# A change to a kernel

A Trainium2 kernel in raw Bass. Each change is traced through the code before it is run; then its result is given, and at the end why.

## The inputs

From the reference program:

~~~python
D_MODEL = 2048
BATCH = 1
SEQ = 256
DEPTH = 1
CHUNK = 64
Q_BLOCK = 128
PLE_DIM = 256
FOX_HEADS = 8
FOX_HEAD_DIM = D_MODEL // 16
GLA_HEADS = 4
GLA_KEY_DIM = D_MODEL // 16
GLA_VAL_DIM = D_MODEL // 8
GLA_GATE_RANK = 16
GLA_GATE_TAU = 16.0
D_FF = ((8 * D_MODEL // 3 + 255) // 256) * 256
EPS = 1e-6
FOX_W = FOX_HEADS * FOX_HEAD_DIM
GLA_KW = GLA_HEADS * GLA_KEY_DIM
GLA_VW = GLA_HEADS * GLA_VAL_DIM
IN_SPLITS = (FOX_W, FOX_W, FOX_W, FOX_HEADS, GLA_KW, GLA_KW, GLA_VW, GLA_VW, GLA_GATE_RANK)
D_IN = sum(IN_SPLITS)
kernel_name = "hybrid_fox_gla_macaron_ple"
_drawn_inputs = setup_inputs
def setup_inputs(seed: int = 0) -> dict:
    key = jax.random.key(seed)
    ks = iter(jax.random.split(key, 32))
    f32 = jnp.float32
    def w(shape, fan_in):
        return jax.random.normal(next(ks), (DEPTH,) + shape, f32) * (fan_in ** -0.5)
    def gain(shape):
        return 1.0 + 0.05 * jax.random.normal(next(ks), shape, f32)
    def bias(shape, mean=0.0, std=0.01):
        return mean + std * jax.random.normal(next(ks), shape, f32)
    return {
        "x": jax.random.normal(next(ks), (BATCH, SEQ, D_MODEL), f32),
        "p": jax.random.normal(next(ks), (DEPTH, BATCH, SEQ, PLE_DIM), f32),
        "ffn1_norm": gain((DEPTH, D_MODEL)),
        "ffn1_w_gate": w((D_MODEL, D_FF), D_MODEL),
        "ffn1_w_up": w((D_MODEL, D_FF), D_MODEL),
        "ffn1_w_down": w((D_FF, D_MODEL), D_FF),
        "mix_norm": gain((DEPTH, D_MODEL)),
        "w_in": w((D_MODEL, D_IN), D_MODEL),
        "fox_forget_bias": bias((DEPTH, FOX_HEADS), mean=3.0, std=0.1),
        "gla_gate_up": w((GLA_GATE_RANK, GLA_KW), GLA_GATE_RANK),
        "gla_gate_bias": bias((DEPTH, GLA_KW)),
        "gla_head_norm": gain((DEPTH, GLA_VAL_DIM)),
        "w_branch_fox": w((FOX_W, D_MODEL), FOX_W),
        "w_branch_gla": w((GLA_VW, D_MODEL), GLA_VW),
        "w_merge_gate": w((D_MODEL, 2 * D_MODEL), D_MODEL),
        "b_merge_gate": bias((DEPTH, 2 * D_MODEL)),
        "w_out": w((D_MODEL, D_MODEL), D_MODEL),
        "ffn2_norm": gain((DEPTH, D_MODEL)),
        "ffn2_w_gate": w((D_MODEL, D_FF), D_MODEL),
        "ffn2_w_up": w((D_MODEL, D_FF), D_MODEL),
        "ffn2_w_down": w((D_FF, D_MODEL), D_FF),
        "ple_norm": gain((DEPTH, D_MODEL)),
        "w_ple_proj": w((PLE_DIM, D_MODEL), PLE_DIM),
        "w_ple_gate": w((D_MODEL, D_MODEL), D_MODEL),
        "final_norm": gain((D_MODEL,)),
    }
def setup_inputs(seed=0):
    import zlib
    import numpy as np
    out = dict(_drawn_inputs(seed))
    spreads = {}
    factors = {'fox_forget_bias': 43.144,
     'gla_gate_bias': 8.0,
     'gla_head_norm': 4.05,
     'b_merge_gate': 8.0,
     'ffn2_norm': 3.282,
     'ple_norm': 143.998}
    for name, (base, spread) in spreads.items():
        noise = np.random.default_rng([zlib.crc32(name.encode()), seed]).standard_normal(out[name].shape)
        drawn = base * np.exp(spread * noise) if base else spread * noise
        out[name] = __import__('jax').numpy.asarray(drawn.astype(out[name].dtype))
    for name, factor in factors.items():
        out[name] = (out[name] * factor).astype(out[name].dtype)
    return out
~~~

## The kernel

This version passes the check below. Parts that the changes do not touch are left out, as marked.

~~~python
from collections import namedtuple
from contextlib import ExitStack
import numpy as np
import concourse.bass as bass
from concourse import mybir
P = 128
F32 = mybir.dt.float32
F32R = mybir.dt.float32r
ALU = mybir.AluOpType
ACT = mybir.ActivationFunctionType
AX_X = mybir.AxisListType.X
TOK = 256
TT = TOK // P
D = 2048
KD = D // P
FF = 5632
PARTS = (4, 4, 3)
# ... lines 18 to 25 left out
CHUNK = 64
EPS = 1e-6
COLS = 512
BK = 2
RING = 4
NEG = -3.0e38
FQ, FK, FV, GQ, GK, GV, GR = 0, 8, 16, 24, 28, 32, 40
SLABS = 48
# ... lines 34 to 41 left out
US, HS = 3, 3
QUADS = 4
TALL = 5
HID = 16
FULL = 2
# ... lines 47 to 49 left out
def ffn_pairs():
    pairs, j = [], 0
    for part, ups in enumerate(PARTS):
        kt0 = 4 * sum(PARTS[:part])
# ... lines 54 to 57 left out
PAIR = ffn_pairs()
PAIRS = len(PAIR)
# ... lines 60 to 83 left out
def steps_early(stage, k):
    pair = PAIR[stage[0].pair]
# ... lines 86 to 88 left out
def padded(n):
    return -(-n // RING) * RING
PHASES = {
# ... lines 92 to 99 stand in the diff
    for name, (n, nb) in PHASES.items():
        block[name], group[name] = b, g
        b += n * nb if nb else padded(ffn_items(name)) + (FIRST_BLOCKS if name == "ffn1" else 0)
        g += n
    turn, t = {}, 0
    for name, n in TURNS.items():
        turn[name] = t
# ... lines 107 to 109 left out
def ring_order(stage_of_item, size, first):
    count = len(stage_of_item)
    skips = (size - 1 - first - (count - 1)) % size
    skip_at = [stage_of_item.index(i) for i in SKIP_STAGES[:skips]]
    order, at = [], first
# ... lines 115 to 121 left out
    counts, steps, stages, after = {"raw": [0] * TALL, "trio": [0] * US}, 0, {}, {}
    for name, first in FIRST.items():
# ... lines 124 to 130 left out
        slot, at, made, trio_of = 0, b0, [], {}
# ... lines 132 to 159 left out
        after[block[NEXT_OF[name]]] = (raw_free[0:2], split_after)
    return stages, after
def build(nc, x, x_turned, all_gains, p, ffn1_up, ffn1_w_down, w_in,
# ... lines 163 to 165 left out
    BLOCK, GROUP, TURN, END = starts()
# ... lines 167 to 173 left out
    def split_after(blk):
        first = blk - blk % RING
        return AFTER[first][1][blk % RING // 2] if first in AFTER else blk - RING + 1
    ADDED = {}
    for name, first in FIRST.items():
# ... lines 179 to 181 left out
    ROWS = {"down1": GROUP["ffn1"] + 2 * (PAIRS - 2), "out": GROUP["out"], "down2": GROUP["ffn2"] + 2 * (PAIRS - 2)}
# ... lines 183 to 186 left out
    def sum_number(name, pair, u):
        first = (US + sum(down_shared(part) for part in range(len(PARTS)))) * (name == "ffn2")
# ... lines 189 to 191 left out
    with ExitStack() as ctx:
        def sb(name, shape, dt=F32):
            return ctx.enter_context(nc.sbuf_tensor(name, shape, dt))
        def shared(*views):
            size, made = 0, []
            for name, shape, dt in views:
                with nc.sbuf_tensor(name, shape, dt) as made_one:
# ... lines 199 to 205 left out
        def sem(name):
            return ctx.enter_context(nc.semaphore(name))
# ... lines 208 to 210 left out
        x_hi, x_lo = x_both[:, 0:KD, :], x_both[:, KD:, :]
        slab_r, slab = shared(("slab_r", [P, SLABS, TOK], F32R), ("slab", [P, SLABS, TT, P], F32))
        gates, y_r, more1, more1_r = shared(("gates", [P, 8, TT, COLS], F32), ("y_r", [P, 2 * KD, TOK], F32R),
# ... lines 214 to 219 left out
        scratch = sb("scratch", [P, TT, COLS])
        ident = sb("ident", [P, P])
# ... lines 222 to 224 left out
        gains = sb("gains", [P, 4 * KD + 2])
# ... lines 226 to 272 left out
        hid_full = slab[:, 2 * HID + 4 * HS:2 * HID + 4 * HS + 4, :, :].rearrange("p (u a) b c -> p u a (b c)", u=FULL)
# ... lines 274 to 277 left out
        warm = scratch[:, 0, :]
        log_a = gates[:, 7, :, :]
        thin_flat = gates[:, 6, :, :].rearrange("p t c -> p (t c)")
        thin_raw = thin_flat[:, 0:KD * THIN].rearrange("p (k c) -> p k c", k=KD)
        thin_w = y_r[:, 0:8, :].rearrange("p a (b c) -> p (a b) c", c=P)
        gate_up = gates[0:RANK + 1, 5, 0, :]
        down_t = gates[0:32, 5, 1, 0:TOK]
        embedding = ple_room[:, 0:4, :, :]
# ... lines 286 to 295 stand in the diff
        trio_full = [sem(f"trio_full{i}") for i in range(US)]
        steps_made, parts_copied, combined = sem("steps_made"), sem("parts_copied"), sem("combined")
        half_done = sem("half_done")
# ... lines 299 to 303 left out
        read_out = sem("read_out")
        turned = sem("turned")
        turned_hi = sem("turned_hi")
        turned_lo = sem("turned_lo")
# ... lines 308 to 345 left out
        def _(sp):
            def slot_free(blk):
                first = blk - blk % RING
                if first in AFTER:
                    sp.wait_ge(multiplied, AFTER[first][0][blk % RING // 2])
# ... lines 351 to 357 left out
            def feed_forward(name, w_up, w_down):
                if name == "ffn1":
                    sp.dma_start(raw[:, 0, 0, :], w_up[0, 0, :, 0, :]).then_inc(first_raw, 16)
                    sp.dma_start(raw[:, 0, 1, :], w_up[0, 0, :, 2, :]).then_inc(raw_full[0], 32)
                    for j in range(1, FIRST_BLOCKS):
# ... lines 363 to 370 left out
                        if j % 2 == 0 and 6 <= j < 14:
                            c = (j - 6) // 2
                            columns = slice(COLS * c, COLS * (c + 1))
                            sp.dma_start(h[:, :, columns], x_tm[:, :, columns]).then_inc(x_full[c], 16)
                for stage in STAGES[name]:
                    for it in stage:
# ... lines 377 to 384 left out
                        if pair.kind == "up":
                            source = w_up[pair.n, it.unit]
                            first, second = source[:, 0:2, :], source[:, 2:4, :]
                        else:
                            r = (pair.kt0 + BK * it.unit) * P
                            columns = slice(2 * COLS * pair.n, 2 * COLS * (pair.n + 1))
                            source = w_down[0, r:r + BK * P, columns].rearrange("(k p) c -> p k c", p=P)
                            first, second = [w_down[0, r + k * P:r + (k + 1) * P, columns]
# ... lines 393 to 426 left out
            def store(t, c):
                columns = slice(COLS * c, COLS * (c + 1))
# ... lines 429 to 438 left out
        def _(pool):
# ... lines 440 to 478 left out
            def load_bias(g):
                if g >= 2:
                    pool.wait_ge(read_out, GROUP["merge"] + g - 1)
# ... lines 482 to 522 left out
            pool.dma_start(p_tm, p[0, 0].rearrange("(t p) c -> p t c", p=P)).then_inc(tail_full, 16)
            pool.wait_ge(multiplied, BLOCK["ple"])
# ... lines 525 to 531 left out
        def _(act):
# ... lines 533 to 537 left out
            def split(blk, slot, full):
                act.wait_ge(raw_full[slot], 32 * full)
                if not isinstance(blk, int) or blk >= RING:
                    act.wait_ge(multiplied, split_after(blk) if isinstance(blk, int) else blk - RING + 1)
                nc.scalar.activation(w_hi[:, slot, :, :], raw[:, slot, :, :], ACT.Copy).then_inc(hi_split, 1)
            def splits(blk, j0, j1, full=None):
                for j in range(j0, j1):
                    if full is None:
# ... lines 546 to 561 stand in the diff
                if t == TT - 1:
                    made.then_inc(sumsq_done, 1)
            def square(c):
                for t in range(TT):
                    square_tile(c, t)
            def silu(after, name, pair):
                act.wait_ge(multiplied, after)
                banks = banks_of(name, pair)
                if UP_TURN[name] + 2 * PAIR[pair].n > TURNS["x"]:
                    act.wait_ge(turned, UP_TURN[name] + 2 * PAIR[pair].n - TURNS["x"])
# ... lines 572 to 588 left out
            def copy_parts(name, pair):
# ... lines 590 to 593 left out
                banks = banks_of(name, pair)
# ... lines 595 to 597 left out
                nc.scalar.activation(m5_copy, banks[2][:, :], ACT.Copy).then_inc(parts_copied, 1)
            split_sums_so_far = [0]
            def split_sums(name, pair, u):
                n = sum_number(name, pair, u)
                act.wait_ge(sums_made, n + 1)
                nc.scalar.activation(sums_of(pair, u)[0], m1_copy.rearrange("p (s c) -> p s c", s=4), ACT.Copy).then_inc(sums_hi, 1)
                split_sums_so_far[0] = n + 1
            def turn_hidden(name, pair):
# ... lines 606 to 615 stand in the diff
                    for k, it in enumerate(stage):
                        split_item(name, it)
                        if k == 0 and shared_units(name, i):
                            copy_parts(name, i)
                        if k == 1 and i > 0 and PAIR[i - 1].kind == "up":
# ... lines 621 to 627 left out
                        if k == turned_at(stage) and i > 0 and PAIR[i - 1].kind == "up":
# ... lines 629 to 631 left out
                        if i + 1 in LAST_UP and k == sum_made_at(i) + 4 and shared_units(name, i + 2) == HS:
                            split_sums(name, i + 2, 1)
                        if i in LAST_UP and k == 3:
# ... lines 635 to 641 stand in the diff
            def turn_rows(name, c, hi, gain):
                act.wait_ge(read_out, ROWS[name] + c + 1)
# ... lines 644 to 650 stand in the diff
                    made.then_inc(turned_hi, 1)
                return made
            act.dma_start(x_t[:, 0:BK, :], x_turned[:, 0:BK, :]).then_inc(x_t_full[0], 16)
            act.dma_start(gains[:], all_gains).then_inc(gains_full, 16)
            act.wait_ge(warm_ready, 1)
            nc.scalar.activation(row_inv[:, 0:1], warm[:, 0:1], ACT.Copy)
            b = BLOCK["ffn1"]
            act.wait_ge(first_raw, 16)
            nc.scalar.activation(w_hi[:, 0, 0, :], raw[:, 0, 0, :], ACT.Copy).then_inc(first_hi, 1)
# ... lines 660 to 663 left out
            nc.scalar.activation(w_hi[:, 0, 1, :], raw[:, 0, 1, :], ACT.Copy).then_inc(hi_split, 1)
# ... lines 665 to 683 left out
            def project_out(after, bank, slab0, func=ACT.Copy):
# ... lines 685 to 689 left out
                last.then_inc(read_out, 1)
# ... lines 691 to 708 left out
            nc.scalar.activation(thin_w[:, :, THIN_FOX:THIN_FOX + HEADS], thin_raw[:, :, 0:HEADS], ACT.Copy).then_inc(thin_hi_done, 1)
# ... lines 710 to 716 left out
            nc.scalar.activation(thin_rows[:], fox_bank[0][:, 0:TOK], ACT.Copy).then_inc(thin_copied, 1)
# ... lines 718 to 727 left out
            nc.scalar.activation(thin_rows[0:HEADS, :], fox_bank[0][0:HEADS, 0:TOK], ACT.Copy, scale=-1.0).then_inc(cum_copied, 1)
# ... lines 729 to 741 left out
            nc.scalar.activation(decay[:], turn_bank[0][:, 0:4 * GH], ACT.Exp, scale=1.0 / TAU).then_inc(suffix_exp, 1)
            splits(start, 7, 8)
            def fox_qk_copy(head):
                act.wait_ge(fox_turned, head + 1)
                nc.scalar.activation(qk_t[:, 0:TOK], fox_bank[0][:, 0:TOK], ACT.Copy, scale=DH ** -0.5)
                nc.scalar.activation(qk_t[:, TOK:], fox_bank[0][:, TOK:], ACT.Copy).then_inc(fox_qk, 1)
# ... lines 748 to 753 left out
            def fox_probs_copy(head):
                act.wait_ge(fox_probs_turned, head + 1)
                nc.scalar.activation(probs_t[:], fox_bank[0][:, 0:3 * P], ACT.Copy).then_inc(fox_probs_t, 1)
            def fox_result(head):
                act.wait_ge(fox_mixed, head + 1)
                nc.scalar.activation(slab_r[:, FQ + head, :], fox_bank[1][:, 0:TOK], ACT.Copy).then_inc(fox_y_hi, 1)
# ... lines 760 to 799 left out
                fox_exponentials(g)
            def gate_sigmoid(n):
                nc.scalar.activation(gates[:, n, :, :], gates[:, n, :, :], ACT.Sigmoid).then_inc(sigmoid_done, 1)
# ... lines 803 to 809 stand in the diff
                splits(start, 0, 2)
                if c == 0:
                    fox_probs_copy(7)
                    gla_square(3)
                splits(start, 2, 4)
                if c == 0:
                    fox_result(7)
                    act.wait_ge(read_out, GROUP["merge"] + 8)
# ... lines 818 to 841 left out
            def ple_gate(c):
                _, _, first, banks = next(x for x in PLE_GROUPS if x[:2] == ("G", c))
                if c > 0:
                    act.wait_ge(gained, TT * c)
                act.wait_ge(multiplied, BLOCK["ple"] + first + 8)
# ... lines 847 to 849 left out
            def ple_embedding(c):
                _, _, first, banks = next(x for x in PLE_GROUPS if x[:2] == ("E", c))
                act.wait_ge(multiplied, BLOCK["ple"] + first + 1)
# ... lines 853 to 902 left out
            act.dma_start(out_tm[:, 1, 0:COLS], h[:, 1, 0:COLS]).then_inc(stored, 16)
            act.wait_ge(out_ready_dve, 3 * TT)
            act.dma_start(out_tm[:, 1, COLS:2 * COLS], h[:, 1, COLS:2 * COLS]).then_inc(stored, 16)
        @block.vector
        def _(dve):
# ... lines 908 to 912 left out
            def split(blk, slot):
                dve.wait_ge(hi_split, blk + 1)
                nc.vector.tensor_tensor(w_lo[:, slot, :, :], raw[:, slot, :, :], w_hi[:, slot, :, :].bitcast(F32),
                                        ALU.subtract).then_inc(lo_split, 1)
# ... lines 917 to 934 stand in the diff
                nc.vector.tensor_scalar(meansq[:], meansq[:], 1.0 / D, EPS, ALU.mult, ALU.add).then_inc(meansq_done, 1)
            silus = [0]
            def hidden_out(name, pair):
                banks = banks_of(name, pair)
                for ct in range(2):
                    silus[0] += 1
                    dve.wait_ge(silu_done, silus[0])
                    for t in range(TT):
                        part = scratch[:, t, ct * TOK:(ct + 1) * TOK]
                        last = nc.vector.scalar_tensor_tensor(out=part, in0=banks[2 * ct + t][:, TOK:], scalar=rstd[:, t:t + 1],
                                                              in1=part, op0=ALU.mult, op1=ALU.mult)
                    last.then_inc(read_out, 1)
            def turn_hidden(name, pair):
# ... lines 948 to 956 stand in the diff
                for of, to in zip(raw_parts(name, it), lo_parts(name, it)):
                    n = of.shape[1]
                    last = nc.vector.tensor_tensor(to, of, hi_quad(name, it.quad)[:, at:at + n, :].bitcast(F32), ALU.subtract)
                    at += n
                last.then_inc(lo_split, item_counts(name, it))
            def make_steps(name, it):
# ... lines 963 to 970 left out
                nc.vector.tensor_tensor(t4, w21, q[:, 3, :], ALU.subtract).then_inc(steps_made, 1)
# ... lines 972 to 980 left out
            def make_sums(name, pair, u, hi=None, lo=None):
                if last_added[0] > 0:
                    dve.wait_ge(combined, last_added[0])
                if PAIR[pair].kind == "down":
                    first_up = sum(PARTS[:PAIR[pair].part])
                    dve.wait_ge(turned_lo, UP_TURN[name] + 2 * first_up + u + 1)
# ... lines 987 to 996 left out
                nc.vector.tensor_tensor(to[:, 3, :], a12, to[:, 1, :], ALU.subtract).then_inc(sums_made, 1)
                dve.wait_ge(sums_made, sum_number(name, pair, u) + 1)
            def split_sums(name, pair, u):
# ... lines 1000 to 1002 left out
                nc.vector.tensor_tensor(to_lo, m1_copy.rearrange("p (s c) -> p s c", s=4), to_hi.bitcast(F32),
                                        ALU.subtract).then_inc(sums_lo, 1)
                dve.wait_ge(sums_lo, n + 1)
            def add_rows(c, banks, factor):
                for t in range(TT):
                    rows = h[:, t, COLS * c:COLS * (c + 1)]
                    last = nc.vector.scalar_tensor_tensor(out=rows, in0=banks[t][:, :], scalar=factor,
                                                          in1=rows, op0=ALU.mult, op1=ALU.add)
                last.then_inc(read_out, 1)
            def rows_out(c, after, factor):
                dve.wait_ge(multiplied, after)
# ... lines 1014 to 1020 stand in the diff
                    for k, it in enumerate(stage):
                        if k + 1 < len(stage) and stage[k + 1].kind == "A" and not steps_early(stage, k + 1):
                            make_steps(name, stage[k + 1])
# ... lines 1024 to 1050 left out
                        if i in LAST_UP and k == 2:
                            u = shared_units(name, i + 1) - 1
                            make_sums(name, i + 1, u, slab_r[:, 0:HID, :], slab_r[:, HID:2 * HID, :])
                        if i + 1 in LAST_UP and k == sum_made_at(i) + 4 and shared_units(name, i + 2) == HS:
                            split_sums(name, i + 2, 1)
                        if i in LAST_UP and k == 3:
# ... lines 1057 to 1063 stand in the diff
                dve.wait_ge(half_done, 1 if name == "ffn1" else 2)
                add_rows(2, banks_of(name, PAIRS - 1)[0:2], 0.5)
            def x_part(kt):
                return nc.vector.scalar_tensor_tensor(out=x_lo[:, kt, :], in0=x_t[:, kt, :], scalar=gains[:, kt:kt + 1],
                                                      in1=x_hi[:, kt, :].bitcast(F32), op0=ALU.mult, op1=ALU.subtract)
# ... lines 1069 to 1078 left out
            dve.wait_ge(turned_hi, 1)
            x_part(1).then_inc(turned_lo, 1)
            for j in range(1, FIRST_BLOCKS):
                if j % 2 == 0:
                    unit = j // 2
                    dve.wait_ge(turned_hi, unit + 1)
                    x_part(BK * unit)
                    x_part(BK * unit + 1).then_inc(turned_lo, 1)
# ... lines 1087 to 1104 left out
            nc.vector.tensor_tensor(thin_w[:, :, fox_lo], thin_raw[:, :, 0:HEADS], thin_w[:, :, fox_columns].bitcast(F32),
                                    ALU.subtract).then_inc(thin_lo_done, 1)
# ... lines 1107 to 1124 left out
            nc.vector.scalar_tensor_tensor(out=log_f[:], in0=z, scalar=0.0, in1=thin_e[:],
                                           op0=ALU.min, op1=ALU.subtract).then_inc(log_f_done, 1)
            splits(start, 3, 5)
            dve.wait_ge(down_turned, 1)
            nc.vector.tensor_copy(down_t[0:RANK, :], fox_bank[1][0:RANK, 2 * P:2 * P + TOK]).then_inc(down_ready, 1)
# ... lines 1130 to 1164 left out
            def fox_result(head):
                dve.wait_ge(fox_y_hi, head + 1)
                nc.vector.tensor_tensor(slab_r[:, FK + head, :], fox_bank[1][:, 0:TOK],
                                        slab_r[:, FQ + head, :].bitcast(F32), ALU.subtract).then_inc(fox_y_lo, 1)
# ... lines 1169 to 1185 left out
            def gla_mean(n):
                dve.wait_ge(gla_squares, n + 1)
                nc.vector.tensor_scalar(gla_meansq[:], gla_sumsq[:], 1.0 / DV, EPS, ALU.mult, ALU.add).then_inc(gla_means, 1)
# ... lines 1189 to 1230 left out
            def branch_a_out(c, after):
# ... lines 1232 to 1235 left out
                last.then_inc(read_out, 1)
            def branch_b_out(c, after):
                dve.wait_ge(multiplied, after)
                dve.wait_ge(sigmoid_done, 2 * c + 2)
                for t in range(TT):
                    last = nc.vector.tensor_tensor(gates[:, 4 + c, t, :], acc[2 + t][:, :], gates[:, 4 + c, t, :], ALU.mult)
                after_own(last)
                nc.vector.tensor_tensor(gates[:, c, :, :], gates[:, c, :, :], gates[:, 4 + c, :, :], ALU.add).then_inc(read_out, 1)
# ... lines 1244 to 1250 stand in the diff
                splits(start, 0, 2)
                if c == 0:
                    gla_mean(3)
# ... lines 1254 to 1290 left out
            def ple_out(c):
                dve.wait_ge(embedded, c + 1)
                columns = slice(COLS * c, COLS * (c + 1))
# ... lines 1294 to 1316 left out
            nc.vector.tensor_scalar(meansq[:], meansq[:], 1.0 / D, EPS, ALU.mult, ALU.add).then_inc(means_begun, 1)
            dve.wait_ge(means_begun, 1)
            for t in range(TT):
                rows = h[:, t, 3 * COLS:]
                dve.wait_ge(sigmoid_done, 8 + TT * 3 + t + 1)
                after_own(nc.vector.tensor_tensor(scratch[:, t, :], embedding[:, 3, t, :], scratch[:, t, :], ALU.mult))
                nc.vector.tensor_tensor(rows, rows, scratch[:, t, :], ALU.add).then_inc(final_rows, 1)
                dve.wait_ge(final_rows, t + 1)
                nc.vector.tensor_tensor(embedding[:, 3, t, :], rows, final_gain[:, 3 * COLS:], ALU.mult).then_inc(gained, 1)
# ... lines 1326 to 1328 left out
                for c in (2, 3, 1):
                    nc.vector.tensor_scalar(h[:, t, COLS * c:COLS * (c + 1)], embedding[:, c, t, :], rstd[:, t:t + 1],
                                            None, ALU.mult).then_inc(out_ready_dve, 1)
        @block.tensor
        def _(pe):
            def blocks(blk, bank, hi, lo, j0, j1, nb, slot0=None, tiles=None, banks=None):
                for j in range(j0, j1):
# ... lines 1336 to 1339 left out
                    for k in range(BK):
                        kt = BK * j + k
                        for t in range(TT):
                            tok = slice(t * P, (t + 1) * P)
                            to = (banks or acc[bank:bank + TT])[t][:, :]
                            nc.tensor.matmul(to, hi(kt)[:, tok], w_hi[:, slot, k, :], start=kt == 0, stop=False)
                            nc.tensor.matmul(to, hi(kt)[:, tok], w_lo[:, slot, k, :], start=False, stop=False)
                            last = nc.tensor.matmul(to, lo(kt)[:, tok], w_hi[:, slot, k, :], start=False,
                                                    stop=kt == BK * nb - 1)
                    last.then_inc(multiplied, 1)
            def bank_free(group):
# ... lines 1351 to 1377 stand in the diff
                nc.tensor.matmul(to, x, w_rest, start=False, stop=False, skip_group_check=primed)
                return nc.tensor.matmul(to, x_rest, w, start=False, stop=stop, skip_group_check=primed)
            def plain_part(name, it, ct, hi, lo, primed):
                banks, whole, rest = banks_of(name, it.pair), hi_quad(name, it.quad), lo_parts(name, it)[0]
                for k in range(BK):
                    for t in range(TT):
                        tok, kt = slice(t * P, (t + 1) * P), BK * it.unit + k
                        last = product(banks[2 * ct + t][:, :], hi(kt)[:, tok], lo(kt)[:, tok], whole[:, 2 * k + ct, :],
# ... lines 1386 to 1388 left out
            def shared_products(name, it, hi, lo):
                banks, whole = banks_of(name, it.pair), hi_quad(name, it.quad)
                rest = [part[:, n, :] for part in lo_parts(name, it) for n in range(part.shape[1])]
                first, second = BK * it.unit, BK * it.unit + 1
# ... lines 1393 to 1405 left out
            def tiles_of(first_turn):
                return lambda j: pe.wait_ge(turned_lo, first_turn + j + 1)
            hidden_of = of(slab_r, slab_r, 0, HID)
            def feed_forward(name, x_pair, first_rows=None, p_turn=False):
                down_turn = "down" + name[-1]
                for n, stage in enumerate(STAGES[name]):
# ... lines 1412 to 1416 left out
                    for k, it in enumerate(stage):
                        operand = x_pair if PAIR[it.pair].kind == "up" else hidden_of
                        pe.wait_ge(lo_split, it.at + 1)
                        if it.kind == "A":
                            if it.unit == 0 and i > 0:
                                pe.wait_ge(read_out, GROUP[name] + 2 * i)
                                if hidden_turned:
                                    pe.wait_ge(turned_lo, hidden_turned)
# ... lines 1425 to 1428 left out
                        if it.kind == "S":
                            if PAIR[i].kind == "down" and hidden_turned and it.unit >= PAIR[i].units - 2:
                                pe.wait_ge(turned_lo, hidden_turned)
# ... lines 1432 to 1440 left out
                            for ct in range(2):
                                if name == "ffn2" and n == 0 and k == 0:
                                    pe.wait_ge(read_out, GROUP[name] - 1 + ct)
                                if name == "ffn2" and n == 0 and ct == 0:
                                    pe.wait_ge(turned_lo, TURN["out"] + it.unit + 1)
                                last = plain_part(name, it, ct, *operand, primed)
# ... lines 1447 to 1449 left out
                        if k == 2 and hidden_turned:
                            turn_hidden(name, i - 1)
                        if i == PAIRS - 1 and k == 1:
# ... lines 1453 to 1459 stand in the diff
                turn_rows(down_turn, 2)
            x_of = of(x_hi, x_lo)
            def first_tiles(kt, hi, w):
                for t in range(TT):
                    made = nc.tensor.matmul(acc[t][:, :], hi[:, kt, t * P:(t + 1) * P], w[:, 0, kt, :],
                                            start=kt == 0 and hi is x_hi and w is w_hi, stop=False)
# ... lines 1466 to 1476 left out
            pe.wait_ge(turned_hi, 1)
# ... lines 1478 to 1480 left out
            pe.wait_ge(turned_lo, 1)
            first_tiles(1, x_lo, w_hi).then_inc(multiplied, 1)
            for j in range(1, FIRST_BLOCKS):
                unit, ct = j // 2, j % 2
                pe.wait_ge(turned_lo, unit + 1)
                pe.wait_ge(lo_split, j + 1)
                for k in range(BK):
                    for t in range(TT):
                        tok, kt = slice(t * P, (t + 1) * P), BK * unit + k
# ... lines 1490 to 1518 left out
            for t in range(TT):
                to, rows = fox_bank[1][:, t * P:t * P + P // 2], thin_rows[:, t * P:(t + 1) * P]
# ... lines 1521 to 1595 left out
            def gla_products(n):
# ... lines 1597 to 1603 left out
                for hh in range(2):
                    hd = 2 * pair + hh
                    for half in range(2):
                        rows = slice(half * CHUNK, (half + 1) * CHUNK)
# ... lines 1608 to 1610 left out
            def gla_read_states(n):
                t = n % 2
                pe.wait_ge(gla_state, 2 * n + 2)
                for hh in range(2):
                    for half in range(2):
                        rows = slice(half * CHUNK, (half + 1) * CHUNK)
# ... lines 1617 to 1630 left out
            for g in range(8):
                start, bank = b + 8 * g, 2 * (g % 2)
# ... lines 1633 to 1648 left out
                blocks(start, bank, *x_of, 6, 8, 8)
                fox_mix(g)
            b, g0 = BLOCK["branch"], GROUP["branch"]
            fox_of, gla_of = of(slab_r, slab_r, FQ, FK), of(slab_r, slab_r, GR, GV)
            def turn_merged(c):
# ... lines 1654 to 1660 stand in the diff
                tiles = (lambda j: pe.wait_ge(fox_y_lo, 2 * j + 2)) if c == 0 else None
                blocks(start, 0, *fox_of, 0, 2, 4, tiles=tiles)
                if c == 0:
# ... lines 1664 to 1674 left out
            for c in range(4):
                start, bank = b + 8 * c, 2 * (c % 2)
# ... lines 1677 to 1684 left out
                blocks(start, bank, *x_of, 3, 8, 8, tiles=tiles)
            y_of = of(y_r, y_r, 0, KD)
            feed_forward("ffn2", y_of, first_rows=lambda: turn_rows("out", 3), p_turn=True)
            p_of = of(p_hi, p_lo)
            for kind, c, first, banks in PLE_GROUPS:
                start, at = BLOCK["ple"] + first, ple_banks[banks]
                if kind == "E":
# ... lines 1692 to 1704 stand in the diff
                    blocks(start, 0, *y_of, 0, 8 if c < 3 else 4, 8, tiles=tiles_of(TURN["down2"]) if c == 0 else None,
                           banks=at)
            for t in range(TT):
                tok = slice(t * P, (t + 1) * P)
                for blk in range(END - RING, END):
                    pe.wait_ge(lo_split, blk + 1)
                    for k in range(BK):
                        kt, slot = KD - BK * (END - blk) + k, blk % RING
# ... lines 1713 to 1721 left out
def laid_out(inputs):
# ... lines 1723 to 1727 left out
    half = COLS // 2
    for ffn in ("ffn1", "ffn2"):
        both = np.stack([given[f"{ffn}_w_gate"][0].reshape(UNITS, BK, P, -1, 2, half),
                         given[f"{ffn}_w_up"][0].reshape(UNITS, BK, P, -1, 2, half)], axis=5)
# ... lines 1732 to 1748 left out
~~~

## The check

Each version is built for the chip and then run in the instruction-level simulator with its race detector on. The run must end, and the outputs must be finite and agree with the reference within bounds. A version can fail by a data race, a semaphore race, a deadlock, NaN or inf, wrong values, a read of memory that it has not written, or a refusal by the build. The simulator fills memory that was never written with NaN and refuses most reads of bytes that still belong to an earlier tile.

## Change 1, to the kernel above

~~~diff
--- before.py
+++ after.py
@@ -92,8 +92,8 @@
     "ffn1": (2 * PAIRS, None), "project": (12, 8), "merge": (8, 8), "branch": (8, 4), "out": (4, 8),
     "ffn2": (2 * PAIRS, None), "ple": (4, 9),
 }
-PLE_GROUPS = (("E", 0, 0, "acc0"), ("E", 1, 1, "fox"), ("G", 0, 2, "acc2"), ("E", 2, 10, "fox"),
-              ("G", 1, 11, "acc0"), ("E", 3, 19, "fox"), ("G", 2, 20, "acc2"), ("G", 3, 28, "acc0"))
+PLE_GROUPS = (("E", 0, 0, "acc0"), ("E", 1, 1, "acc2"), ("G", 0, 2, "acc0"), ("E", 2, 10, "acc2"),
+              ("G", 1, 11, "fox"), ("E", 3, 19, "acc2"), ("G", 2, 20, "acc0"), ("G", 3, 28, "fox"))
 TURNS = {"x": 8, "up1": 22, "down1": 8, "branch": 8, "out": 8, "up2": 22, "p": 1, "down2": 8}
 def starts():
     block, group, b, g = {}, {}, 0, 0
@@ -286,10 +286,18 @@
         final_gain = ple_room[:, 4:6, :, :].rearrange("p g t c -> p (g t c)")
         p_tm = slab[:, 12:14, :, :].rearrange("p a b c -> p (a b c)").rearrange("p (t c) -> p t c", t=TT)
         p_hi, p_lo = slab_r[:, 14:16, :], slab_r[:, 28:30, :]
-        acc = [ctx.enter_context(nc.psum_tensor(f"acc{i}", [P, COLS], F32)) for i in range(4)]
-        turn_bank = [ctx.enter_context(nc.psum_tensor(f"turn{i}", [P, COLS], F32)) for i in range(2)]
-        fox_bank = [ctx.enter_context(nc.psum_tensor(f"fox{i}", [P, COLS], F32)) for i in range(2)]
+        x_set = ctx.enter_context(nc.psum_tensor("acc", [P, 4, COLS], F32))
+        y_set = ctx.enter_context(nc.psum_tensor("turn", [P, 4, COLS], F32))
+        acc = [x_set[:, i, :] for i in range(4)]
+        turn_bank, fox_bank = [y_set[:, i, :] for i in range(2)], [y_set[:, 2 + i, :] for i in range(2)]
         x_banks, y_banks = acc, [*turn_bank, *fox_bank]
+        HALF = P // 2
+        def in_halves(ap):
+            return ap.rearrange("p (n h c) -> p h n c", h=2, c=HALF)
+        def turned_halves(banks, first, count):
+            return banks[:, :, HALF * first:HALF * (first + count)].rearrange("p h (n c) -> p h n c", c=HALF)
+        def set_of(name, pair):
+            return x_set if banks_of(name, pair) is x_banks else y_set
         def banks_of(name, pair):
             return x_banks if pair % 2 == 0 else y_banks
         tall_full = [sem(f"tall_full{i}") for i in range(TALL)]
@@ -546,16 +554,15 @@
                         split(blk + j, (blk + j) % RING, filled(blk + j))
                     else:
                         split(blk + j, j % RING, full + j // RING)
-            def turn_gained(t, hi, kt, gain):
+            def turn_gained(t, n, hi, kt, gain):
                 act.wait_ge(turned, t + 1 - TURNS["x"])
                 for k in range(2):
-                    last = nc.scalar.activation(hi[:, kt + k, :], turn_bank[t % 2][:, k * TOK:(k + 1) * TOK],
+                    last = nc.scalar.activation(in_halves(hi[:, kt + k, :]), turned_halves(y_set[:, 2 * n:2 * n + 2, :], 2 * k, 2),
                                                 ACT.Copy, scale=gains[:, gain + kt + k:gain + kt + k + 1])
                 last.then_inc(turned_hi, 1)
-            def turn_plain(t, bank, out_ap):
+            def turn_plain(t, n, out_ap):
                 act.wait_ge(turned, t + 1 - TURNS["x"])
-                nc.scalar.activation(out_ap, turn_bank[bank][:, :].rearrange("p (k c) -> p k c", k=2), ACT.Copy)\
-                    .then_inc(turned_hi, 1)
+                nc.scalar.activation(in_halves(out_ap.rearrange("p k c -> p (k c)")), turned_halves(y_set[:, 2 * n:2 * n + 2, :], 0, 4), ACT.Copy).then_inc(turned_hi, 1)
             def square_tile(c, t):
                 made = nc.scalar.activation(scratch[:, t, :], h[:, t, COLS * c:COLS * (c + 1)], ACT.Square,
                                             accum_out=sumsq[:, t, c:c + 1])
@@ -606,10 +613,10 @@
                 for ct in range(2):
                     t = UP_TURN[name] + 2 * PAIR[pair].n + ct
                     act.wait_ge(turned, t + 1 - TURNS["x"])
-                    kt, bank = PAIR[pair].kt0 + 2 * ct, banks_of(name, pair)[2 * ct][:, :].rearrange("p (k c) -> p k c", k=2)
+                    kt, halves = PAIR[pair].kt0 + 2 * ct, turned_halves(set_of(name, pair)[:, 2 * ct:2 * ct + 2, :], 0, 4)
                     if kt < BK * FULL:
-                        nc.scalar.activation(hid_full[:, kt // BK, :, :], bank, ACT.Copy)
-                    nc.scalar.activation(slab_r[:, kt:kt + 2, :], bank, ACT.Copy).then_inc(turned_hi, 1)
+                        nc.scalar.activation(in_halves(hid_full[:, kt // BK, :, :].rearrange("p k c -> p (k c)")), halves, ACT.Copy)
+                    nc.scalar.activation(in_halves(slab_r[:, kt:kt + 2, :].rearrange("p k c -> p (k c)")), halves, ACT.Copy).then_inc(turned_hi, 1)
             def feed_forward(name, normed, hi, gain, rows=None, p_turn=False):
                 for n, stage in enumerate(STAGES[name]):
                     i = FIRST[name] + n
@@ -635,7 +642,7 @@
                             split_sums(name, i + 1, shared_units(name, i + 1) - 1)
                         if i == PAIRS - 1 and k == 3:
                             if p_turn:
-                                turn_plain(TURN["p"], TURN["p"] % 2, p_hi)
+                                turn_plain(TURN["p"], 0, p_hi)
                             turn_rows("down" + name[-1], 0, hi, gain)
                         if i == PAIRS - 1 and k == 5:
                             turn_rows("down" + name[-1], 1, hi, gain)
@@ -644,7 +651,7 @@
                 act.wait_ge(sumsq_done, 4 * {"down1": 1, "out": 2, "down2": 3}[name] + c)
                 square(c)
                 for k in range(2):
-                    turn_gained(TURN[name] + 2 * c + k, hi, 4 * c + 2 * k, gain)
+                    turn_gained(TURN[name] + 2 * c + k, k, hi, 4 * c + 2 * k, gain)
             def x_part(kt):
                 made = nc.scalar.activation(x_hi[:, kt, :], x_t[:, kt, :], ACT.Copy, scale=gains[:, kt:kt + 1])
                 if kt % BK == BK - 1:
@@ -803,7 +810,7 @@
             def turn_merged(c):
                 for k in range(2):
                     t = TURN["branch"] + 2 * c + k
-                    turn_plain(t, t % 2, x_hi[:, 4 * c + 2 * k:4 * c + 2 * k + 2, :])
+                    turn_plain(t, k, x_hi[:, 4 * c + 2 * k:4 * c + 2 * k + 2, :])
             b = BLOCK["branch"]
             for c in range(4):
                 start = b + 8 * c
@@ -917,18 +924,22 @@
             def splits(blk, j0, j1, slot0=None):
                 for j in range(j0, j1):
                     split(blk + j, (blk + j) % RING if slot0 is None else (slot0 + j) % RING)
-            def turn_gained(t, hi, lo, kt, gain):
+            def turn_gained(t, n, hi, lo, kt, gain):
                 dve.wait_ge(turned_hi, t + 1)
                 for k in range(2):
-                    last = nc.vector.scalar_tensor_tensor(
-                        out=lo[:, kt + k, :], in0=turn_bank[t % 2][:, k * TOK:(k + 1) * TOK],
-                        scalar=gains[:, gain + kt + k:gain + kt + k + 1], in1=hi[:, kt + k, :].bitcast(F32),
-                        op0=ALU.mult, op1=ALU.subtract)
+                    for tok in range(TT):
+                        tokens = slice(tok * P, (tok + 1) * P)
+                        last = nc.vector.scalar_tensor_tensor(
+                            out=lo[:, kt + k, tokens].rearrange("p (h c) -> p h c", h=2),
+                            in0=y_set[:, 2 * n:2 * n + 2, HALF * (2 * k + tok):HALF * (2 * k + tok + 1)],
+                            scalar=gains[:, gain + kt + k:gain + kt + k + 1],
+                            in1=hi[:, kt + k, tokens].bitcast(F32).rearrange("p (h c) -> p h c", h=2),
+                            op0=ALU.mult, op1=ALU.subtract)
                 last.then_inc(turned_lo, 1)
-            def turn_plain(t, bank, hi_ap, lo_ap):
+            def turn_plain(t, n, hi_ap, lo_ap):
                 dve.wait_ge(turned_hi, t + 1)
-                nc.vector.tensor_tensor(lo_ap, turn_bank[bank][:, :].rearrange("p (k c) -> p k c", k=2),
-                                        hi_ap.bitcast(F32), ALU.subtract).then_inc(turned_lo, 1)
+                nc.vector.tensor_tensor(in_halves(lo_ap.rearrange("p k c -> p (k c)")), turned_halves(y_set[:, 2 * n:2 * n + 2, :], 0, 4),
+                                        in_halves(hi_ap.bitcast(F32).rearrange("p k c -> p (k c)")), ALU.subtract).then_inc(turned_lo, 1)
             def mean_square(n):
                 dve.wait_ge(sumsq_done, 4 * n + 4)
                 after_own(nc.vector.tensor_reduce(meansq[:], sumsq[:], AX_X, ALU.add))
@@ -948,9 +959,10 @@
                 for ct in range(2):
                     t, kt = UP_TURN[name] + 2 * PAIR[pair].n + ct, PAIR[pair].kt0 + 2 * ct
                     dve.wait_ge(turned_hi, t + 1)
-                    nc.vector.tensor_tensor(slab_r[:, HID + kt:HID + kt + 2, :],
-                                            banks_of(name, pair)[2 * ct][:, :].rearrange("p (k c) -> p k c", k=2),
-                                            slab_r[:, kt:kt + 2, :].bitcast(F32), ALU.subtract).then_inc(turned_lo, 1)
+                    nc.vector.tensor_tensor(in_halves(slab_r[:, HID + kt:HID + kt + 2, :].rearrange("p k c -> p (k c)")),
+                                            turned_halves(set_of(name, pair)[:, 2 * ct:2 * ct + 2, :], 0, 4),
+                                            in_halves(slab_r[:, kt:kt + 2, :].bitcast(F32).rearrange("p k c -> p (k c)")),
+                                            ALU.subtract).then_inc(turned_lo, 1)
             def split_item(name, it):
                 dve.wait_ge(hi_split, it.at + 1)
                 at = 0
@@ -1014,7 +1026,7 @@
                 add_rows(c, acc[2 * (c % 2):2 * (c % 2) + 2], factor)
             def turn_rows(name, c, hi, lo, gain):
                 for k in range(2):
-                    turn_gained(TURN[name] + 2 * c + k, hi, lo, 4 * c + 2 * k, gain)
+                    turn_gained(TURN[name] + 2 * c + k, k, hi, lo, 4 * c + 2 * k, gain)
             def feed_forward(name, hi, lo, next_hi, next_lo, gain, first_rows=None, later_rows=None, p_turn=False):
                 for n, stage in enumerate(STAGES[name]):
                     i = FIRST[name] + n
@@ -1057,7 +1069,7 @@
                             split_sums(name, i + 1, shared_units(name, i + 1) - 1)
                         if i == PAIRS - 1 and k == 3:
                             if p_turn:
-                                turn_plain(TURN["p"], TURN["p"] % 2, p_hi, p_lo)
+                                turn_plain(TURN["p"], 0, p_hi, p_lo)
                             turn_rows("down" + name[-1], 0, next_hi, next_lo, gain)
                         if i == PAIRS - 1 and k == 5:
                             turn_rows("down" + name[-1], 1, next_hi, next_lo, gain)
@@ -1244,7 +1256,7 @@
             def turn_merged(c):
                 for k in range(2):
                     t, kt = TURN["branch"] + 2 * c + k, 4 * c + 2 * k
-                    turn_plain(t, t % 2, x_hi[:, kt:kt + 2, :], x_lo[:, kt:kt + 2, :])
+                    turn_plain(t, k, x_hi[:, kt:kt + 2, :], x_lo[:, kt:kt + 2, :])
             b = BLOCK["branch"]
             for c in range(4):
                 start = b + 8 * c
@@ -1351,27 +1363,29 @@
                 pe.wait_ge(read_out, group - 1)
             def of(hi_tensor, lo_tensor, hi0=0, lo0=0):
                 return (lambda kt: hi_tensor[:, hi0 + kt, :]), (lambda kt: lo_tensor[:, lo0 + kt, :])
-            def turn(t, bank, tile):
-                if not isinstance(t, int) or t >= 2:
-                    pe.wait_ge(turned_lo, t - 1)
+            def turn_tiles(banks, n, tile):
+                for tok in range(TT):
+                    for half in range(2):
+                        rows = slice(half * HALF, (half + 1) * HALF)
+                        last = nc.tensor.transpose(banks[:, half, HALF * (2 * n + tok):HALF * (2 * n + tok + 1)],
+                                                   tile(tok)[rows], ident[rows, rows])
+                return last
+            def turn(t, n, tile):
+                pe.wait_ge(turned_lo, t if t == TURN["down2"] else t - 1)
                 for k in range(2):
-                    for tok in range(TT):
-                        at = k * TOK + tok * P
-                        last = nc.tensor.transpose(turn_bank[bank][:, at:at + P], tile(k, tok), ident[:])
+                    last = turn_tiles(y_set[:, 2 * n:2 * n + 2, :], k, lambda tok: tile(k, tok))
                 last.then_inc(turned, 1)
             def turn_rows(name, c):
                 pe.wait_ge(read_out, ROWS[name] + c + 1)
                 for n in range(2):
                     t = TURN[name] + 2 * c + n
-                    turn(t, t % 2, lambda k, tok: h[:, tok, (4 * c + 2 * n + k) * P:(4 * c + 2 * n + k + 1) * P])
+                    turn(t, n, lambda k, tok: h[:, tok, (4 * c + 2 * n + k) * P:(4 * c + 2 * n + k + 1) * P])
             def turn_hidden(name, pair):
                 pe.wait_ge(read_out, GROUP[name] + 2 * pair + 2)
                 for ct in range(2):
                     for k in range(2):
-                        for tok in range(TT):
-                            at = k * TOK + tok * P
-                            last = nc.tensor.transpose(banks_of(name, pair)[2 * ct][:, at:at + P],
-                                                       scratch[:, tok, ct * TOK + k * P:ct * TOK + (k + 1) * P], ident[:])
+                        columns = slice(ct * TOK + k * P, ct * TOK + (k + 1) * P)
+                        last = turn_tiles(set_of(name, pair)[:, 2 * ct:2 * ct + 2, :], k, lambda tok: scratch[:, tok, columns])
                     last.then_inc(turned, 1)
             def product(to, x, x_rest, w, w_rest, start, stop, primed):
                 nc.tensor.matmul(to, x, w, start=start, stop=False, skip_group_check=primed)
@@ -1453,7 +1467,7 @@
                             if p_turn:
                                 pe.wait_ge(read_out, ROWS[down_turn] + 1)
                                 pe.wait_ge(tail_full, 16)
-                                turn(TURN["p"], TURN["p"] % 2, lambda k, tok: p_tm[:, tok, k * P:(k + 1) * P])
+                                turn(TURN["p"], 0, lambda k, tok: p_tm[:, tok, k * P:(k + 1) * P])
                             turn_rows(down_turn, 0)
                         if i == PAIRS - 1 and k == 3:
                             turn_rows(down_turn, 1)
@@ -1654,7 +1668,7 @@
                 pe.wait_ge(read_out, g0 + 2 * c + 2)
                 for n in range(2):
                     t = TURN["branch"] + 2 * c + n
-                    turn(t, t % 2, lambda k, tok: gates[:, c, tok, (2 * n + k) * P:(2 * n + k + 1) * P])
+                    turn(t, n, lambda k, tok: gates[:, c, tok, (2 * n + k) * P:(2 * n + k + 1) * P])
             for c in range(4):
                 start = b + 8 * c
                 bank_free(g0 + 2 * c)
@@ -1692,13 +1706,15 @@
                     if c == 0:
                         pe.wait_ge(turned_lo, TURN["p"] + 1)
                         bank_free(GROUP["ple"])
-                    elif c > 1:
+                    elif c == 1:
+                        pe.wait_ge(read_out, GROUP["ple"])
+                    else:
                         pe.wait_ge(embedded, c)
                     blocks(start, 0, *p_of, 0, 1, 1, banks=at)
                     if c == 1:
                         turn_rows("down2", 3)
                 else:
-                    if c == 1:
+                    if c == 0:
                         pe.wait_ge(embedded, 1)
                     if c > 1:
                         pe.wait_ge(sigmoid_done, 8 + TT * (c - 1))
~~~

### Trace

1. Hunks in order.
   - PLE_GROUPS: E1, E2 and E3 move to "acc2", G0 and G2 to "acc0", G1 and G3 to "fox".
   - PSUM: eight one-bank tensors become `x_set` and `y_set`, each [128, 4, 512]. `turn_bank` is y_set 0-1 and `fox_bank` is y_set 2-3. Helpers `in_halves`, `turned_halves` and `set_of` are new.
   - ACT `turn_gained`, `turn_plain`, `turn_hidden`: read a pair of banks 2n, 2n+1.
   - ACT call sites pass n (0 for p, k elsewhere).
   - DVE `turn_gained` (split by token tile), `turn_plain`, `turn_hidden` and call sites: the same bank pairs.
   - PE `turn_tiles`, `turn`, `turn_rows`, `turn_hidden`, p and merged calls: two 64-row transposes per tile, half 0 to the even bank and half 1 to the odd bank. The wait on `turned_lo` has a special case for `TURN["down2"]`.
   - PE PLE waits: E1 waits `read_out`, later E wait `embedded`, G0 waits `embedded` 1.

2. Space: [128, 4, 512] fp32 is 8 KiB per partition, four banks; two of these make 16 KiB, exactly the eight banks. Each matmul output stays inside one bank (64 columns at offset at most 192).

3. Are the half transposes legal? Input `tile(tok)[rows]` starts at partition 0 or 64, and `ident[rows, rows]` starts at the same partition and is a 64×64 identity. Output is [128, 64]. The two row tiles can run together, and the Trainium skill's PSUM page forbids different row tiles in one bank at the same time. Here half 0 always goes to the even bank of the pair and half 1 to the odd bank, so tok 0/half 1 (odd bank) and tok 1/half 0 (even bank) never share one. Closed by `banks[:, half, ...]`.

4. Indices. Column 64·(2n+tok) within `turn_tiles` gives 0, 64, 128, 192 for (k, tok) = (0,0), (0,1), (1,0), (1,1). Readers: `turned_halves(..., 2*k, 2)` covers 128k to 128k+127, split as [h, tok, c]. `in_halves` on 256 tokens is (n h c) with n = tok, so token 128·tok + 64·h + c receives bank h, column 64·(2k+tok)+c. This agrees. With four groups, n is 2k+tok over 512 columns, also agreeing. DVE reads only one PSUM operand in each instruction, and `hi` uses the same view. Values are right if ordering is right.

5. New bank footprint. Before, turn t touched one bank, `turn_bank[t % 2]`. After, n = 0 touches turn0 and turn1, and n = 1 touches fox0 and fox1. So every second turn now writes fox banks. Who used these last at each site?

6. PLE. E0 in acc0 follows `bank_free(GROUP["ple"])`; E1 in acc2 follows all readouts through `pe.wait_ge(read_out, GROUP["ple"])`. G0 reuses acc0 after `embedded` 1; E2 reuses acc2 after `embedded` 2; E3 after 3. G2 in acc0 waits `sigmoid_done` 8+2, and G3 in fox waits 8+4. G1 in fox comes after G0, whose `tiles_of(TURN["down2"])` waits cover all eight turned_lo counts, so the last fox turn has been read. These close.

7. Turn reuse. Turn t waits `turned_lo >= t-1`, which covers index t-2, the previous turn of the same n. The p turn has n = 0 and the first down2 turn also has n = 0, so t-1 must be done; `t if t == TURN["down2"]` supplies this. Closed between turns themselves.

8. Does anything else still own the fox banks when n = 1 fires at a phase boundary? Take the end of ffn1. PARTS (4, 4, 3) give 11 up pairs, as 22 up turns confirm, and each part has two down pairs of 1024 columns, so PAIRS = 17. `banks_of` gives even pairs `x_banks` and odd pairs `y_banks`. Pair 15 (columns 0-1023) therefore accumulates in y_set: with `banks[2 * ct + t]`, c = 0 is in turn0/turn1 and c = 1 in fox0/fox1. Pair 16 uses acc. `ROWS["down1"]` = GROUP + 30, the count before pair 15's two readouts.

9. PE then runs `turn_rows("down1", 0)` in the stage of pair 16. It does `pe.wait_ge(read_out, ROWS[name] + 0 + 1)`: only c = 0 has been added to h. Then:
   - n = 0: t = TURN, wait turned_lo TURN-1, writes turn0/turn1. These were read for c = 0. Safe.
   - n = 1: t = TURN+1, wait turned_lo >= TURN, met once all earlier up1 turns are read. It writes fox0/fox1, which hold c = 1 of pair 15.
   The readout of c = 1 is signalled by `read_out` ROWS+2, and that is waited for only in `turn_rows(name, 1)`. In the old code both n stayed in turn0/turn1, so ROWS+1 sufficed.

10. Is there another wait in that stage that covers ROWS+2? `if it.kind == "A": if it.unit == 0 and i > 0: pe.wait_ge(read_out, GROUP[name] + 2 * i)` would, at i = 16, demand GROUP+32 = ROWS+2. Its count, all pairs through i-1, matches freeing the set of pair i-1 for pair i+1, so A items in stage i appear to belong to pair i+1. Stage 16 has no pair 17, so this wait would be absent there. The stage-building lines are left out, so this is inference. No S-item wait in that stage is on `read_out`.

11. Could DVE order make it safe? `add_rows` increments `read_out` after its last instruction for one c, so c = 0 and c = 1 signal separately; the exact placement for pair 15 is left out. Each c = 1 pass reads 512 PSUM columns twice on DVE, while PE only has eight short transposes between ROWS+1 and the first fox write. Nothing printed makes PE wait for it; a PE write into a bank that DVE reads is a bank conflict, and the transposes would also destroy c = 1 sums.

12. Same place in ffn2: the p turn runs first, and down2's n = 0 waits turned_lo TURN, that is DVE's p `turn_plain`, placed at k == 3 in DVE order. If c = 1 was added before that, ffn2 is ordered. ffn1 has no p turn, so this cover is missing there.

13. Other boundaries. `turn_rows("out", c)` runs while out groups sit in acc, so y_set is free of sums. `turn_merged(0)` writes fox after branch blocks that wait on `fox_y_lo`. The later of those waits are left out. No fault shown there.

14. Weighing: layout, legality and PLE handover hold. The first problem met is at the end of ffn1: turn TURN["down1"]+1 writes fox0/fox1 with only ROWS+1 awaited while DVE's c = 1 readout of those banks is unordered against it. A race report is expected before any value comparison.

Verdict before the run: it fails with a data race (chance of passing: 17 in 100).

### Result

The version failed with a data race.

~~~text
PsumBankConflict: PSUM bank conflict (core 0): PE WRITE(turn) and the earlier DVE READ(turn) both use PSUM bank 6, partitions 0-31, and nothing orders them: the earlier instruction is DVE instruction #590 and engine PE is only synchronized with DVE instructions through #589.
Prior Instruction I-5193 : DVE TensorScalarPtr out=[dt.float32@h_set+512:[[4096, 128], [1, 512]]] in=[dt.float32@turn_set+1024:[[2048, 128], [1, 512]], 0.5, dt.float32@h_set+512:[[4096, 128], [1, 512]]] op0=AluOpType.mult reverse0=False op1=AluOpType.add reverse1=False apply_transpose=False is_tensor_scalar_addr=False is_scalar_tensor_tensor=True is_tensor_tensor_scan=False negate_second_output=False 
Current Instruction I-10754 :  PE Matmult wait:S[turned_lo]>=30 out=[dt.float32@turn_set+1024:[[2048, 128], [1, 64]]] in=[dt.float32@ident_set:[[128, 64], [1, 64]], dt.float32@h_set+256:[[4096, 64], [1, 128]]] start_tensor_calc=True stop_tensor_calc=True is_transpose=True tile_size=(64, 128) tile_position=(0, 0) 
Prior Instruction Traceback:
  File 
~~~

## Trying a fix

Step 9 found it: bank 6 is fox0, `turn_set+1024`; DVE #590 reads it into `h_set+512`, column group 1. The PE transpose carries `turned_lo` 30, so it is turn 31, n = 1. The first down turns need ROWS+2; "out" sums lie in `acc` and do not.

~~~diff
--- before.py
+++ after.py
@@ -1377,5 +1377,5 @@
                 last.then_inc(turned, 1)
             def turn_rows(name, c):
-                pe.wait_ge(read_out, ROWS[name] + c + 1)
+                pe.wait_ge(read_out, ROWS[name] + max(c + 1, 1 if name == "out" else 2))
                 for n in range(2):
                     t = TURN[name] + 2 * c + n
~~~

The higher count makes both readouts of pair 15 precede the first fox write, in ffn1 and ffn2; later calls keep their counts. DVE #590 directly follows #589, the last instruction PE had been ordered after, so the second readout likely needs nothing from these turns and a deadlock is unlikely. The remaining risk is a hidden conflict in left-out code, chiefly `turn_merged` against reads of the fox banks, or the PLE tail. Chance of passing: 73 in 100.

The patched version passed the check.

The run confirms the added order under the check; the patched version was not run on a chip. The wait cures the fault but adds order: "The first down turns need ROWS+2" is true of n = 1; n = 0 writes turn0/turn1 and needs ROWS+1. A wait for ROWS+2 before n = 1 alone would leave n = 0 free of the second readout. The forecast's word on deadlock rested partly on left-out lines, since the waits before DVE #590 are not printed.

## Why change 1 failed

The Trainium skill's PSUM page gives the rule: two engines must not use one bank and quadrant at the same time. It lists a hardware error and wrong data, and the transposes could overwrite unread sums, so a chip is exposed too (not run). Before the change, `turn` wrote `turn_bank[t % 2]` and no fox bank, so the first readout's count covered it.

The trace in hindsight. The forecast was right. Steps 8 and 9 decided it and hold.

Step 10 inferred from left-out stage building that no A item supplies ROWS + 2 in the last stage; the message shows that no earlier wait ordered this write after the readout. Step 11 left the exact placement of that readout open; the message shows it unordered.

Step 12's cover for ffn2 still rests on left-out lines. The patched version raises the wait for down2 as well, so the result does not show whether ffn2 needed it. The closures of steps 3, 4, 6 and 7 agree with the patched version, which keeps those lines and passes.

To carry over. When a change makes a write reach more PSUM banks, list the last accesses by other engines to each newly touched bank at every call site, and check that some wait before the write orders it after them. A count that shows only the readout of a neighbouring bank does not.
